# A change to a kernel

A Trainium2 kernel in raw Bass. Each change is traced through the code before it is run; then its result is given, and at the end why.

## The inputs

From the reference program:

~~~python
D_MODEL = 2048
BATCH = 1
SEQ = 256
DEPTH = 1
GRID_W = 64
CTX_LEN = 256
EPS = 1e-6
N_BRANCH = 3
N_MOD = 6
N_HEADS = 16
N_KV_HEADS = 4
HEAD_DIM = 128
GROUP = N_HEADS // N_KV_HEADS
ROPE_PAIRS = HEAD_DIM // 4
ROPE_THETA = 10000.0
Q_BLOCK = 128
Q_WIDTH = N_HEADS * HEAD_DIM
KV_WIDTH = N_KV_HEADS * HEAD_DIM
LRU_WIDTH = D_MODEL
LRU_BLOCKS = 16
LRU_BLOCK = LRU_WIDTH // LRU_BLOCKS
LRU_CONV = 4
LRU_C = 8.0
SC_WIDTH = D_MODEL
SC_CONV = 3
PEER_HEADS = 8
PEER_NKEYS = 128
PEER_EXPERTS = PEER_NKEYS * PEER_NKEYS
PEER_QDIM = 256
PEER_TOPK = 16
PEER_BLOCK = 64
IN_SPLITS = (Q_WIDTH, KV_WIDTH, KV_WIDTH, LRU_WIDTH, LRU_WIDTH, SC_WIDTH, SC_WIDTH, SC_WIDTH, N_BRANCH * D_MODEL)
IN_WIDTH = Q_WIDTH + 2 * KV_WIDTH + 2 * LRU_WIDTH + 3 * SC_WIDTH + N_BRANCH * D_MODEL
kernel_name = 'hybrid_dit_gqa_rglru_shortconv_peer'
~~~

The reference program's inputs, by name, type and shape:

~~~text
x: float32 [1, 256, 2048]
c: float32 [1, 2048]
ctx: float32 [1, 256, 2048]
c_ctx: float32 [2048]
w_mod: float32 [1, 2048, 12288]
b_mod: float32 [1, 12288]
norm_mix: float32 [1, 2048]
norm_ffn: float32 [1, 2048]
w_in: float32 [1, 2048, 19456]
q_norm: float32 [1, 128]
k_norm: float32 [1, 128]
lru_conv_w: float32 [1, 4, 2048]
lru_conv_b: float32 [1, 2048]
lru_wa: float32 [1, 2, 16, 128, 128]
lru_ba: float32 [1, 2, 2048]
lru_wx: float32 [1, 2, 16, 128, 128]
lru_bx: float32 [1, 2, 2048]
lru_lambda: float32 [1, 2, 2048]
sc_conv_w: float32 [1, 3, 2048]
sc_conv_b: float32 [1, 2048]
w_o_attn: float32 [1, 2048, 2048]
w_o_lru: float32 [1, 2048, 2048]
w_o_sc: float32 [1, 2048, 2048]
w_out: float32 [1, 2048, 2048]
peer_wq: float32 [1, 2048, 2048]
peer_k1: float32 [1, 8, 128, 128]
peer_k2: float32 [1, 8, 128, 128]
peer_u: float32 [1, 16384, 2048]
peer_v: float32 [1, 16384, 2048]
~~~

## The kernel

This version passes the check below. Parts that the changes do not touch are left out, as marked.

~~~python
import itertools
import numpy as np
import concourse.bass as bass
from concourse import mybir
from contextlib import ExitStack
F32 = mybir.dt.float32
F32R = mybir.dt.float32r
U32 = mybir.dt.uint32
ALU = mybir.AluOpType
ACT = mybir.ActivationFunctionType
AX = mybir.AxisListType
P = 128
D = 2048
KT = D // P
# ... lines 15 to 27 left out
RING = 4
# ... lines 29 to 53 left out
PW = _at
# ... lines 55 to 64 left out
    def __init__(self, sem, names, primed=False):
        self.sem, self.names, self.ahead, self.next = sem, list(names), len(names) if primed else 0, 0
# ... lines 67 to 74 left out
def build(nc, a_stream, a_params, a_consts, a_x, a_ctx, a_gates, a_gains, a_crow, a_wmod, a_bmod, a_gffn, a_keys, a_u, a_v, out):
    ctx = ExitStack()
    with ctx:
        m_dram = nc.dram_tensor("m_rows", [4, D], F32, kind="Internal").ap()
        m_flat = m_dram.rearrange("r (c n) -> (r c) n", n=P)
        def sem(name):
            return ctx.enter_context(nc.semaphore(name))
# ... lines 82 to 88 left out
        W = [sb(f"w{s}", s * HB, [P, HK, CW]) for s in range(RING)]
        R_SPLIT = RING * HB
# ... lines 91 to 105 left out
        R_C = 204800
        par = sb("par", R_C, [P, PW])
# ... lines 108 to 114 left out
        def pc(name, i=0, n=1):
            return par[:, PCOLS[name][0] + i:PCOLS[name][0] + i + n]
# ... lines 117 to 152 left out
        mcols = sb("mcols", R_D + 2240, [P, MT])
        mcb = sb("mcb", R_D + 2496, [P, MT])
        gcol = sb("gcol", R_D + 2752, [P, KT])
        fsq = sb("fsq", R_D + 2816, [P, 2, NW])
        kT = sb("kT", R_E, [P, KVH, 2 * T])
        vT = sb("vT", R_E + 8192, [P, 4, KVH * HD])
        o = R_BR
        kA = sb("kA", o, [P, 4, KVH * HD]); o += 8192
        kQ = sb("kQ", o, [P, 4, KVH * HD]); o += 8192
        kP = sb("kP", o, [P, 2, KVH * HD]); o += 4096
        cosk = sb("cosk", o, [P, 2, HD]); o += 1024
        sink = sb("sink", o, [P, 2, HD]); o += 1024
        gain = sb("gain", o, [P, 2, HD]); o += 1024
        kss = sb("kss", o, [P, 4 * KVH]); o += 64
        kri = sb("kri", o, [P, 4 * KVH]); o += 64
        o = R_HC
        qA = sb("qA", o, [P, 2, 4 * HD]); o += 4096
        qB = sb("qB", o, [P, 2, 4 * HD]); o += 4096
        pr = sb("pr", o, [P, 3, 2 * T]); o += 6144
        pT = sb("pT", o, [P, 2, 4, T]); o += 8192
        qT_ = sb("qT_", o, [P, 2, 4, T]); o += 8192
        peak = sb("peak", o, [P, 4]); o += 32
        bias_ = sb("bias", o, [P, 4]); o += 32
        psum_ = sb("psum", o, [P, 4]); o += 32
        pinv = sb("pinv", o, [P, 4]); o += 32
        qss = sb("qss", o, [P, 8]); o += 32
        qri = sb("qri", o, [P, 2, 8]); o += 64
        assert o <= R_HC + 32768
        cg = sb("cg", R_HC, [P, 2 * T])
        cu = sb("cu", R_HC + 2048, [P, 2, T + SC_TAPS - 1])
        cv = sb("cv", R_HC + 4128, [P, 2, T])
        cb = sb("cb", R_HC + 6176, [P, 2 * T])
        yf = pair("y", R_HC)
        x2 = sb("x2", R_HX, [P, 2, D])
        xm = sb("xm", R_E, [P, WIDE])
        hN = [sb(f"hN{t}", at, [P, D]) for t, at in enumerate((R_Y, R_HC + 24576))]
        hS = [sb(f"hS{t}", at, [P, D]) for t, at in enumerate((R_HX + 16384, R_HC + 16384))]
        hT = sb("hT", R_HC, [P, KT, T])
        NU, NV = 4, 8
        U = [sb(f"u{i}", R_HX + 16384 + 8192 * i, [P, D]) for i in range(NU)]
        WX = [sb(f"wx{s}", R_SPLIT + s * HB, [P, HK, CW]) for s in range(4)]
        V = [sb(f"v{i}", at, [P, D]) for i, at in enumerate(
            [R_Y + 16384, R_Y + 8192, 2 * HB, 3 * HB] + [R_SPLIT + 8192 * i for i in range(4)])]
        acc = sb("acc", R_HX + 16384 + 8192 * NU, [P, 2, D])
        WA = [sb(f"wa{s}", R_HX + 16384 + 8192 * NU + s * HB, [P, HK, CW]) for s in range(2)]
        m2r = sb("m2r", R_E + 16384, [P, D])
        m3r = sb("m3r", R_Y + 8192, [P, D])
        m4r = sb("m4r", R_BR, [P, D])
        gfr = sb("gfr", R_BR + 8192, [P, D])
        m5r = sb("m5r", R_HC + 16384, [P, D])
        o = R_Y + 24576
        keys = sb("keys", o, [P, 2, NKEYS]); o += 1024
        qT = sb("qT", o, [P, 3, 2, T]); o += 6144
        rep = sb("rep", o, [P, 2 * NKEYS]); o += 1024
        cand = sb("cand", o, [P, TOPK, TOPK]); o += 1024
        crep = sb("crep", o, [P, TOPK, TOPK]); o += 1024
        oh = sb("oh", o, [P, TOPK, TOPK]); o += 1024
        dg = sb("dg", o, [P, 4, P]); o += 2048
        tv = sb("tv", o, [P, 2, TOPK]); o += 128
        ti = sb("ti", o, [P, 2, TOPK], U32); o += 128
        tif = sb("tif", o, [P, 2, TOPK]); o += 128
        ts_ = sb("ts_", o, [P, TOPK]); o += 64
        tp = sb("tp", o, [P, TOPK], U32); o += 64
        tph = sb("tph", o, [P, 2, TOPK], U32); o += 128
        tpf = sb("tpf", o, [P, 2, TOPK]); o += 128
        te = sb("te", o, [P, 2, TOPK]); o += 128
        tn = sb("tn", o, [P, 8]); o += 32
        assert o <= R_E + 16384 + 3 * WIDE * 4
        o = R_D + 2848
        idx = sb("idx", o, [P, 2, 2, TOPK], U32); o += 256
        gate = sb("gate", o, [P, 2, TOPK]); o += 128
        dot = sb("dot", o, [P, 2, TOPK]); o += 128
        gw = sb("gw", o, [P, TOPK]); o += 64
        gs = sb("gs", o, [P, TOPK]); o += 64
        wt = sb("wt", o, [P, 2, TOPK]); o += 128
        assert o <= ARENA, o
        fst = sb("fst", R_D + 1184, [P, 8])
        junk2 = sb("junk2", R_E + 2048, [P, WIDE])
        ps = ctx.enter_context(nc.psum_tensor("ps", [P, 8, 2 * T], F32))
        arrived = [sem(f"arrived{s}") for s in range(RING)]
# ... lines 233 to 239 stand in the diff
        crow_in, brow_in, m_stored = sem("crow_in"), sem("brow_in"), sem("m_stored")
        rows_in = sem("rows_in")
        keys_in, stored = sem("keys_in"), sem("stored")
        wx_in = [sem(f"wx_in{s}") for s in range(4)]
        wa_in = [sem(f"wa_in{s}") for s in range(2)]
        u_in = [sem(f"u_in{i}") for i in range(NU)]
        v_in = [sem(f"v_in{i}") for i in range(NV)]
        A0 = Steps(sem("act_start"), ["sig", "ez"] + [f"ss{i}" for i in range(4)] + ["rt", "xn0", "xn1"])
        V0_ = Steps(sem("dve_start"), ["ones", "tiny", "eps", "st", "sh", "sl", "neg", "abs", "z2", "rz", "s", "s2", "q0"]
                    + [f"q{i}" for i in range(1, 8)] + ["s1", "mx", "sp", "c4", "c8", "rin"] + ["xn2", "xn3"])
        P0 = Steps(sem("pe_start"), [f"xT{k}" for k in range(KT)])
        MODS, MP = MOD_H // 4, 4
        FREED = (3, 4, 7, 8)
        mod_hi, mod_lo = sem("mod_hi"), sem("mod_lo")
        xt_copied = [sem("xt_dve"), sem("xt_act")]
        rows_copied, rows_turned = sem("rows_copied"), sem("rows_turned")
        VM = Steps(sem("dve_mod"), ["b0", "b1", "s0", "s1"])
        AH = Steps(sem("act_h"), ["vc", "hc", "hx"])
        VV = Steps(sem("dve_v"), ["x"])
        VH = Steps(sem("dve_h"), [f"lo_{w}" for w in "cx"])
        SIDES = (("c", hc, 0, 1), ("x", hx, T, 0))
        PL = Steps(sem("pe_lru"), [f"g{b}{d}{w}" for b in (0, 1) for d in (0, 1) for w in "ri"], primed=True)
        AD = Steps(sem("act_pad"), ["pad0", "pad1"], primed=True)
        AL = Steps(sem("act_lru"), ["gq"] + [w for b in (0, 1) for w in
                   [f"{w}{b}" for w in ("r0_", "i0_", "r1_", "i1_", "t0_", "t1_", "e0_", "e1_", "sq", "rc")] + ([] if b else ["gs"])], primed=True)
        VT = Steps(sem("dve_taps"), [f"tap{b}{k}" for b in (0, 1) for k in range(4)], primed=True)
        VL = Steps(sem("dve_lru"), [w for b in (0, 1) for w in [f"iu{b}"] + ([] if b else ["gp", "gx"])
                   + [f"{w}{b}" for w in ("n1", "n2", "a", "dq", "dr", "sf", "sc", "sx", "hs")] + ([] if b else ["gl"])
                   + [f"{w}{b}" for w in ("ly", "bh", "bl")]], primed=True)
        VZ = Steps(sem("dve_pad"), ["lru", "sc"])
        AO = [Steps(sem(f"act_out{b}"), ["sg"], primed=True) for b in range(3)]
        VO = [Steps(sem(f"dve_out{b}"), ["z"] + ["ya"] * (b > 0), primed=True) for b in range(3)]
        PY = Steps(sem("pe_y"), ["t"])
        AY = Steps(sem("act_y"), ["h0", "h1"])
        YL = Steps(sem("dve_y"), ["l0", "l1"])
        AC = Steps(sem("act_silu"), ["sig"])
        VY = Steps(sem("dve_silu"), ["s"])
        PT = Steps(sem("pe_mrows"), ["t"])
        VB = Steps(sem("dve_mrows"), ["b", "c", "g"])
        gains_in = sem("gains_in")
        k_squared, k_rooted, k_turned, k_stored, v_stored = (sem(f"k_{w}") for w in ("squared", "rooted", "turned", "stored", "values"))
        VK = Steps(sem("dve_keys"), ["ck", "sk0", "sk1", "cq", "sq0", "sq1", "ss", "rc", "n0", "g0", "n1", "g1"]
                   + [f"{w}{i}" for i in (2, 3) for w in ("n", "c", "s0", "s1", "a")])
        q_squared, q_rooted, q_turned, q_stored = (sem(f"q_{w}") for w in ("squared", "rooted", "turned", "stored"))
        VN = Steps(sem("dve_rope"), ["c0", "c1", "ss", "s00", "s01", "a0", "s10", "s11", "a1", "rc", "sc"])
        scored, p_turned, heads_done = sem("scored"), sem("p_turned"), sem("heads_done")
        exps_done, p_stored = sem("exps_done"), sem("p_stored")
        VQ = Steps(sem("dve_peaks"), ["mx", "nm"])
        VP = Steps(sem("dve_norms"), ["rs", "pn"])
        VH_ = Steps(sem("dve_heads"), ["hi", "lo"])
        AS = Steps(sem("act_sc"), ["cg0", "cg1"], primed=True)
        VS = Steps(sem("dve_sc"), [w for i in (0, 1) for w in [f"cu{i}"] + [f"k{k}{b}_{i}" for k in range(SC_TAPS) for b in (0, 1)] + [f"{w}{i}" for w in ("bg", "bh", "bl")]], primed=True)
        VW = Steps(sem("dve_wout"), [f"{w}{c}{t}" for c in (0, 1) for t in (0, 1) for w in ("m", "a")], primed=True)
        VF = Steps(sem("dve_ffn"), ["g1"] + [w for t in (0, 1) for w in (f"ss{t}", f"rc{t}", f"x{t}1", f"hm{t}", f"ha{t}")] + ["acc0"])
        first_half = sem("first_half")
        m5_masked, m5_spread, m5_in = sem("m5_masked"), sem("m5_spread"), sem("m5_in")
        AF = Steps(sem("act_ffn"), [f"sq{c}{t}" for c in range(NW - 1) for t in (0, 1)] + ["pre"]
                   + [w for t in (0, 1) for w in [f"sq{NW - 1}{t}", f"rt{t}", f"x{t}0"] + [f"h{k}_{t}" for k in range(KT)]])
        PF = Steps(sem("pe_ffn"), [f"t{k}_{t}" for t in (0, 1) for k in range(KT)])
        PQ = Steps(sem("pe_first"), ["a0", "b0", "b1"])
        VQ0 = Steps(sem("dve_first"), ["r0", "q0"])
        AQ0 = Steps(sem("act_first"), ["r1"])
        VI = Steps(sem("dve_indices"), ["ma0", "ia0", "mr0", "ma1", "ia1", "mr1", "cand", "ma2", "ia2", "mr2", "fi", "hi", "lo", "fp", "o1", "p1", "e1", "o2", "p2", "e2", "idx"])
        PR = Steps(sem("pe_route"), ["s0", "s1"])
        AR = Steps(sem("act_queries"), ["q"])
        AX_ = Steps(sem("act_gates"), ["ex0", "ex1"])
        top = [f"{w}{s}" for s in (0, 1) for w in ("ma", "ia", "mr", "mb", "ib")]
        VR = Steps(sem("dve_route"), [w + f"_{t}" for t in (0, 1) for w in top + ["cand", "ma2", "ia2", "mr2", "mb2", "ib2",
                   "fi", "nm", "hi", "lo", "fp", "o1", "p1", "e1", "o2", "p2", "e2", "idx", "rg", "gt"]])
        AG = Steps(sem("act_gelu"), ["sg0", "sg1"])
        AE = Steps(sem("act_experts"), [f"dg{t}{k}" for t in (0, 1) for k in range(TOPK)], primed=True)
        VE = Steps(sem("dve_experts"), [w for t in (0, 1) for w in [f"d{t}{k}" for k in range(TOPK)]
                   + [f"{w}{t}" for w in ("g1", "g2", "g3", "g4", "w")]], primed=True)
        VA = Steps(sem("dve_adds"), ["ac0", "ac1"], primed=True)
        PE_ = Steps(sem("pe_experts"), [f"v{t}{k}" for t in (0, 1) for k in range(TOPK)], primed=True)
        VX = Steps(sem("dve_last"), ["m", "o", "m1", "p1"] + [f"{w}{b}" for b in range(4) for w in "xo"])
        ON_DVE = (1, 3, 5, 7, 9, 11, 13)
        ON_PE = tuple(k for k in range(TOPK) if k not in ON_DVE)
        last_pe, last_dve, last_bank, last_dg = sem("last_pe"), sem("last_dve"), sem("last_bank"), sem("last_dg")
        def query_bank(h):
            return h if h < 4 else (4, 7)[h % 2]
        def last_used(k):
            return (last_dve, ON_DVE.index(k) + 1) if k in ON_DVE else (last_pe, ON_PE.index(k) + 1)
        PRIMED_V = [VT, VL] + VO + [VS, VW, VE, VA]
        PRIMED_A = [AD, AL] + AO + [AS, AE]
        PRIMED_P = [PL, PE_]
        block = ctx.enter_context(nc.Block())
        def apart(engine):
# ... lines 328 to 334 stand in the diff
                    .then_inc(arrived[s], 16)
            def by_pe(i0, i1):
                with sp.Fori(i0, i1) as i:
                    for s in range(RING):
                        sp.wait_ge(piece_used, i * (2 * RING) + 2 * (s - RING + 1))
                        load(i, s)
            for i in range(1, LRU0 // RING + 1):
                for s in (2, 0, 3, 1):
                    if s < 2:
                        sp.wait_ge(mod_lo, MP * (i - 1) + 2 * (s + 1))
                    else:
                        sp.wait_ge(piece_used, 8 * (i - 1) + 4 * s - 6)
                    sp.dma_start(W[s][:, :, :], a_stream[i * RING + s].rearrange("p (k n) -> p k n", n=CW)).then_inc(arrived[s], 16)
            with sp.Fori(LRU0 // RING + 1, WQ0 // RING + 1) as i:
                for s in range(RING):
                    sp.wait_ge(lo_done, i * (2 * RING) + 2 * (s - RING + 1 - LRU0))
                    load(i, s)
            sp.wait_ge(piece_used, 2 * WQ0 - 3)
            for s in range(4):
                sp.dma_start(WX[s][:, :, :], a_stream[WQ0 + 4 + s].rearrange("p (k n) -> p k n", n=CW)).then_inc(wx_in[s], 16)
            for h, of in ((4, 0), (6, 4), (7, 6)):
                for s in (0, 1):
                    sp.wait_ge(piece_used, 2 * (WQ0 + 2 * of + s + 1))
                    sp.dma_start(W[s][:, :, :], a_stream[WQ0 + 2 * h + s].rearrange("p (k n) -> p k n", n=CW)).then_inc(arrived[s], 16)
            sp.wait_ge(*VX.at(0, "o"))
            sp.wait_ge(v_in[NV - 1], PH * (2 * TOPK // NV) * 16)
            sp.dma_start(out[0], acc[:, 0, :]).then_inc(stored, 16)
            for b in range(4):
                sp.wait_ge(*VX.at(0, f"o{b}"))
                sp.dma_start(out[1][:, b * WIDE:(b + 1) * WIDE], acc[:, 1, b * WIDE:(b + 1) * WIDE]).then_inc(stored, 16)
            sp.wait_ge(stored, 80)
        @block.tensor
        def _(pe):
            for st_ in PRIMED_P:
                pe.sem_inc(st_.sem, st_.ahead)
            mm = nc.tensor.matmul
            def pieces(first, turn, per, p0, n):
                for p in range(p0, p0 + n):
                    pe.wait_ge(lo_done, turn * per + 2 * (first - LRU0) + p + 1)
                    yield (p - p0) * PIECE, wh[p % SPLITS], wl[p % SPLITS]
            def proj(first, turn, p0, outs, moving, per=8, part=range(4)):
                for p in part:
                    (k0, hi, lo), = pieces(first, turn, per, p0 + p, 1)
                    for kk in range(PIECE):
                        k = p * PIECE + kk
                        started = set()
                        for blk in (0, 1):
                            cols = slice(blk * P, (blk + 1) * P)
                            for w, parts in ((hi, (0, 1)), (lo, (0,))):
                                for i, src in enumerate(moving):
                                    bank, c0 = outs(blk, i)
                                    for part_ in parts:
                                        last = mm(ps[:, bank, c0:c0 + T], w[:, kk, cols], src[part_][:, k, :],
                                                  start=(k == 0 and bank not in started), stop=(k == KT - 1), skip_group_check=True)
                                        started.add(bank)
                    last.then_inc(piece_used, 1)
            def proj_both(first, turn, p0, banks, per=8, part=range(4)):
                for p in part:
                    (k0, hi, lo), = pieces(first, turn, per, p0 + p, 1)
                    for kk in range(PIECE):
                        k = p * PIECE + kk
                        for blk in (0, 1):
                            cols = slice(blk * P, (blk + 1) * P)
                            for n, (w, part_) in enumerate(((hi, 0), (hi, 1), (lo, 0))):
                                last = mm(ps[:, banks + blk, :].rearrange("p (s t) -> p s t", s=2), w[:, kk, cols], both[:, :, part_, k, :],
                                          start=(k == 0 and n == 0), stop=(k == KT - 1 and n == 2), skip_group_check=True)
                    last.then_inc(piece_used, 1)
            def tokens(first, turn, per, p0, outs, still):
                for p in range(4):
                    (k0, hi, lo), = pieces(first, turn, per, p0 + p, 1)
                    for kk in range(PIECE):
                        k = p * PIECE + kk
                        for t, (src, tile) in enumerate(still):
                            out_, first_in_bank = outs(t)
                            cols = slice(tile * P, (tile + 1) * P)
                            mm(out_, src[0][:, k, cols], hi[:, kk, :], start=(k == 0 and first_in_bank), stop=False, skip_group_check=True)
                            mm(out_, src[0][:, k, cols], lo[:, kk, :], start=False, stop=False, skip_group_check=True)
                            last = mm(out_, src[1][:, k, cols], hi[:, kk, :], start=False, stop=(k == KT - 1), skip_group_check=True)
                    last.then_inc(piece_used, 1)
            def wide(first, turn, per, p0, bank, src, part=range(8), still=None, free=True):
# ... lines 415 to 462 left out
            pe.wait_ge(par_in, 32)
# ... lines 464 to 674 left out
            def first_queries(k, t):
                q, kk = divmod(k, HK)
                if kk == 0 and t == 0:
                    pe.wait_ge(arrived[q], 16 * (WQ0 // RING + 1))
# ... lines 679 to 714 left out
            first_scores(1)
            def route(h):
                for q in (0, 1):
                    if h == 1:
                        w, in_, n = W[2 + q], arrived[2 + q], 16 * (WQ0 // RING + 1)
                    elif h < 4:
                        w, in_, n = WX[2 * h + q - 4], wx_in[2 * h + q - 4], 16
                    elif h == 5:
                        w, in_, n = WA[q], wa_in[q], 16
                    else:
                        w, in_, n = W[q], arrived[q], 16 * (WQ0 // RING + {4: 2, 6: 3, 7: 4}[h])
                    pe.wait_ge(in_, n)
                    if h > 5 and q == 0:
                        pe.wait_ge(*AR.at(h - 2, "q"))
                    for kk in range(HK):
                        k = q * HK + kk
                        for blk in (0, 1):
                            last = mm(ps[:, query_bank(h), blk * T:(blk + 1) * T], w[:, kk, blk * P:(blk + 1) * P], hT[:, k, :],
                                      start=(k == 0 and blk == 0), stop=(k == KT - 1), skip_group_check=True)
                    last.then_inc(piece_used, 2)
            def scores(h):
                pe.wait_ge(*AR.at(h, "q"))
                pe.wait_ge(*VR.at(h - 1, "ib1_1"))
                pe.wait_ge(keys_in, h * 16 + 16)
                for t in (0, 1):
                    for s in (0, 1):
                        last = mm(ps[:, 5 + t, s * NKEYS:(s + 1) * NKEYS], qT[:, h % 3, s, t * P:(t + 1) * P], keys[:, s, :],
                                  start=(s == 0), stop=True, skip_group_check=True)
                    last.then_inc(*PR.inc(f"s{t}"))
            def experts(h, t, scored=None):
                for k in range(TOPK):
                    n = t * TOPK + k
                    pe.wait_ge(v_in[n % NV], h * (2 * TOPK // NV * 16) + 16 * (n // NV + 1))
                    pe.wait_ge(*AE.at(h, f"dg{t}{k}"))
                    if k == 0:
                        pe.wait_ge(*(VA.at(h, "ac0") if t else VA.at(h - 1, "ac1")))
                    for b in range(4):
                        last = mm(ps[:, b, :], dg[:, k % 4, :], V[n % NV][:, b * 512:(b + 1) * 512],
                                  start=(k == 0), stop=(k == TOPK - 1))
                    last.then_inc(*PE_.inc(f"v{t}{k}"))
                    if scored is not None and k == TOPK // 2:
                        scores(scored)
            def last_half():
                pe.wait_ge(m5_in, 1)
                for j, k in enumerate(ON_PE):
                    n = TOPK + k
                    pe.wait_ge(v_in[n % NV], (PH - 1) * (2 * TOPK // NV * 16) + 16 * (n // NV + 1))
                    pe.wait_ge(last_dg, j + 1)
                    for b in range(4):
                        last = mm(ps[:, 4 + b, :], dg[:, j % 4, :], V[n % NV][:, b * 512:(b + 1) * 512], start=(j == 0), stop=(k == TOPK - 1))
                        if k == TOPK - 1:
                            last.then_inc(last_bank, 1)
                    if k < TOPK - 1:
                        last.then_inc(last_pe, 1)
            pe.wait_ge(*AF.at(0, f"h{KT - 1}_1"))
            route(1)
            route(2)
            scores(1)
            route(3)
            route(4)
            route(5)
            pe.wait_ge(*AR.at(3, "q"))
            def spread_m5():
                pe.wait_ge(*VR.at(PH - 1, "ib1_1"))
                pe.wait_ge(*AR.at(PH - 1, "q"))
                pe.wait_ge(m5_masked, 1)
                for b in range(4):
                    last = mm(ps[:, 4 + b, :], ones[0:MT, :], m5r[0:MT, b * WIDE:(b + 1) * WIDE], start=True, stop=True)
                last.then_inc(m5_spread, 1)
            for h in range(PH):
                if h == PH - 1:
                    spread_m5()
                experts(h, 0)
                if 6 <= h + 4 < PH:
                    route(h + 4)
                if h + 1 < PH:
                    experts(h, 1, h + 2 if h + 2 < PH else None)
            last_half()
        @block.scalar
        def _(act):
# ... lines 795 to 803 stand in the diff
                act.wait_ge(arrived[p // 2], 16 * (c + 1))
                if c:
                    act.wait_ge(piece_used, 8 * (c - 1) + FREED[p])
                fn(wh[m % SPLITS][:, :, :], W[p // 2][:, p % 2 * PIECE:(p % 2 + 1) * PIECE, :], ACT.Copy).then_inc(mod_hi, 1)
            def tiles(c):
                act.wait_ge(*VM.at(c, "s1"))
                for k in (2 * c, 2 * c + 1):
                    for w, to, at, v in SIDES:
                        x, scale, bias = xT[:, k, at:at + T], mcol[:, KT + k, v:v + 1], mcol[:, k, v:v + 1]
                        if w == "c":
                            fn(x, x, ACT.Identity, scale=scale, bias=bias).then_inc(*AH.inc("vc"))
                            act.wait_ge(*AH.at(k, "vc"))
                        else:
                            act.wait_ge(*VV.at(k, "x"))
                        fn(to[0][:, k, :], x, ACT.Copy).then_inc(*AH.inc("h" + w))
            for m in range(4):
                mod_split(m)
            act.dma_start(xs[:, 0:2, :], a_ctx.rearrange("(t p) d -> p t d", p=P)).then_inc(xs_in, 16)
            act.dma_start(xs[:, 2:4, :], a_x.rearrange("(t p) d -> p t d", p=P)).then_inc(xs_in, 16)
            act.wait_ge(*V0_.at(0, "abs"))
            fn(lm[2][:, :], lm[1][:, :], ACT.Exp, scale=-1.0).then_inc(*A0.inc("ez"))
            for m in range(4, 8):
                mod_split(m)
            act.wait_ge(xs_in, 32)
            for i in range(4):
                if i:
                    act.wait_ge(*A0.at(0, f"ss{i - 1}"))
                fn(junk[:, :], xs[:, i, :], ACT.Square, accum_out=ssq[:, i:i + 1]).then_inc(*A0.inc(f"ss{i}"))
                mod_split(8 + i)
            act.wait_ge(*A0.at(0, "ss3"))
            act.wait_ge(*V0_.at(0, "eps"))
            fn(rin0[:, :], ssq[:, :], ACT.Sqrt, scale=1.0 / D, bias=tiny[:, 1:2]).then_inc(*A0.inc("rt"))
            mod_split(12)
            act.wait_ge(*V0_.at(0, "rin"))
            for i in (0, 1):
                fn(xs[:, i, :], xs[:, i, :], ACT.Copy, scale=rin0[:, i:i + 1]).then_inc(*A0.inc(f"xn{i}"))
                mod_split(13 + i)
            mod_split(15)
            for k in range(1, KT, 2):
                act.wait_ge(*P0.at(0, f"xT{k}"))
                fn(xT[:, k, :], ps[:, 4 + k % 4, :], ACT.Copy).then_inc(xt_copied[1], 1)
            def split(first, turn, per, p, slots=None):
                s, q = (p // 2) % RING, p % 2
                act.wait_ge(arrived[s], turn * (per * 2) + 16 * ((first + p // 2) // RING + 1))
                if slots:
                    fn(slots[p - 12][:, :, :], W[s][:, q * PIECE:(q + 1) * PIECE, :], ACT.Copy).then_inc(hi_done, 1)
                    return
                act.wait_ge(piece_used, turn * per + (2 * first + p - SPLITS + 1))
                fn(wh[p % SPLITS][:, :, :], W[s][:, q * PIECE:(q + 1) * PIECE, :], ACT.Copy).then_inc(hi_done, 1)
            for c in range(4, MODS):
                for p in range(4):
                    mod_split(MP * c + p)
                for i in {4: (0, 1), 5: (2, 3), 6: (4, 5)}.get(c, ()):
                    tiles(i)
            split(LRU0, 0, 0, 0)
            split(LRU0, 0, 0, 1)
            tiles(MODS - 2)
            split(LRU0, 0, 0, 2)
            tiles(MODS - 1)
            split(LRU0, 0, 0, 3)
            act.wait_ge(*VZ.at(0, "lru"))
            act.dma_start(wg[:, :, :, :], a_gates[0].rearrange("p (b g n) -> p b g n", b=2, g=4)).then_inc(wg_in, 16)
            split(LRU0, 0, 0, AHEAD - 1)
            split(LRU0, 0, 0, 5)
            split(LRU0, 0, 0, 6)
            def pads(j, used):
                act.wait_ge(piece_used, used)
                for b in (0, 1):
                    act.wait_ge(*VT.at(j - 1, f"tap{b}3"))
                    fn(pad[:, b, :, LRU_TAPS // 2:LRU_TAPS // 2 + T], ps[:, b, :].rearrange("p (s t) -> p s t", s=2), ACT.Copy)\
                        .then_inc(*AD.inc(f"pad{b}"))
            pads(0, 2 * LRU0 + 4)
            split(LRU0, 0, 0, 7)
            def lru_turn(j, more):
                def gates(b):
                    for d in (0, 1):
                        for w, name in enumerate(("ba", "bx")):
                            act.wait_ge(*PL.at(j, f"g{b}{d}{'ri'[w]}"))
                            fn(ps[:, 3 + 2 * w + d, :], ps[:, 3 + 2 * w + d, :], ACT.Sigmoid,
                               bias=par[:, bass.ds(j * 2 + (PCOLS[name][0] + d * KT + b), 1)]).then_inc(*AL.inc(f"{'ri'[w]}{d}_{b}"))
# ... lines 884 to 1124 left out
            def turn(h):
                more = h + 1 < PH
                diagonals(h, 0, h + 1 if more else None)
                gelus(h, 1)
                if h + 4 < PH:
                    queries(h + 4)
                if h + 2 < PH:
                    load_keys(h + 2)
                if more:
                    diagonals(h, 1, h + 1)
                    gelus(h + 1, 0)
            act.wait_ge(piece_used, 2 * (WQ0 + 2))
            fn(dg[:, 2:4, :], ps[:, 3, 0:CW].rearrange("p (s n) -> p s n", s=2), ACT.Copy).then_inc(*AQ0.inc("r1"))
            act.wait_ge(*PQ.at(0, "b1"))
            fn(qT[:, 0, :, P:T], ps[:, 2, CW:2 * CW].rearrange("p (s n) -> p s n", s=2), ACT.Copy).then_inc(*AR.inc("q"))
            queries(1)
            load_keys(1)
            queries(2)
            gates(0, 1)
            queries(3)
            gelus(0, 0)
            for h in range(PH):
                turn(h)
            act.wait_ge(*VE.at(PH - 1, "w1"))
            for j, k in enumerate(ON_PE):
                act.wait_ge(*(last_used(ON_PE[j - 4]) if j >= 4 else PE_.at(PH - 1, f"v0{TOPK - 4 + j}")))
                fn(dg[:, j % 4, :], ident, ACT.Copy, scale=wt[:, 1, k:k + 1]).then_inc(last_dg, 1)
        @block.vector
        def _(dve):
            for st_ in PRIMED_V:
                dve.sem_inc(st_.sem, st_.ahead)
            tt, tsc, stt = nc.vector.tensor_tensor, nc.vector.tensor_scalar, nc.vector.scalar_tensor_tensor
            nc.vector.memset(ones[:, :], 1.0).then_inc(*V0_.inc("ones"))
            nc.vector.memset(tiny[:, 0:1], TINY).then_inc(*V0_.inc("tiny"))
            nc.vector.memset(tiny[:, 1:2], EPS).then_inc(*V0_.inc("eps"))
            dve.wait_ge(*A0.at(0, "sig"))
            tt(sT[:, :, :].rearrange("p k v -> p (k v)"), sig0[:, :], pc("c", 0, 2 * KT), ALU.mult).then_inc(*V0_.inc("st"))
            dve.wait_ge(*V0_.at(0, "st"))
            def low(first, turn, per, p, extra=False):
                s, q = (p // 2) % RING, p % 2
                dve.wait_ge(hi_done, turn * per + (2 * (first - LRU0) + p + 1))
                if extra:
                    tt(el[p - 12][:, :, :], W[s][:, q * PIECE:(q + 1) * PIECE, :], eh[p - 12][:, :, :].bitcast(F32), ALU.subtract).then_inc(lo_done, 1)
                    return
                tt(wl[p % SPLITS][:, :, :], W[s][:, q * PIECE:(q + 1) * PIECE, :], wh[p % SPLITS][:, :, :].bitcast(F32), ALU.subtract)\
                    .then_inc(lo_done, 1)
            def mod_low(m):
                c, p = divmod(m, MP)
                dve.wait_ge(mod_hi, m + 1)
                tt(wl[m % SPLITS][:, :, :], W[p // 2][:, p % 2 * PIECE:(p % 2 + 1) * PIECE, :], wh[m % SPLITS][:, :, :].bitcast(F32), ALU.subtract)\
                    .then_inc(mod_lo, 1)
            def mod_rows(c):
                if c >= 2:
                    dve.wait_ge(rows_turned, c - 1)
                dve.wait_ge(piece_used, 8 * c + 8)
                nc.vector.tensor_copy(mrow[0:4, c % 2, 0:CW], ps[0:4, 2 * (c % 2), 0:CW]).then_inc(rows_copied, 1)
                nc.vector.tensor_copy(mrow[0:2, c % 2, CW:2 * CW], ps[0:2, 2 * (c % 2) + 1, 0:CW]).then_inc(rows_copied, 1)
            def mod_cols(c):
                dve.wait_ge(rows_turned, c + 1)
                got = ps[:, 4, 0:8].rearrange("p (b v) -> p b v", v=4)
                shift, scale = mcol[:, 2 * c:2 * c + 2, :], mcol[:, KT + 2 * c:KT + 2 * c + 2, :]
                wide_ = lambda x: x.unsqueeze(2).to_broadcast([P, 2, 2])
                tt(shift, got[:, :, 0:2], wide_(pc("b_mod", 2 * c, 2)), ALU.add).then_inc(*VM.inc("b0"))
                stt(scale, ps[:, 4, 8:12].rearrange("p (b v) -> p b v", v=2), 1.0, wide_(pc("b_mod", KT + 2 * c, 2)), ALU.add, ALU.add).then_inc(*VM.inc("b1"))
                dve.wait_ge(*VM.at(c, "b1"))
                tt(shift, shift, got[:, :, 2:4], ALU.add).then_inc(*VM.inc("s0"))
                tt(scale, scale, wide_(pc("norm_mix", 2 * c, 2)), ALU.mult).then_inc(*VM.inc("s1"))
            def values_x(c):
                dve.wait_ge(*VM.at(c, "s1"))
                for k in (2 * c, 2 * c + 1):
                    x = xT[:, k, T:2 * T]
                    tsc(x, x, mcol[:, KT + k, 0:1], mcol[:, k, 0:1], ALU.mult, ALU.add).then_inc(*VV.inc("x"))
            def tile_lows(c):
                for k in (2 * c, 2 * c + 1):
                    for w, to, at, v in SIDES:
                        dve.wait_ge(*AH.at(k, "h" + w))
                        tt(to[1][:, k, :], xT[:, k, at:at + T], to[0][:, k, :].bitcast(F32), ALU.subtract).then_inc(*VH.inc("lo_" + w))
            nc.vector.tensor_copy(sS[:, :, 0:2], sT[:, :, :]).then_inc(*V0_.inc("sh"))
            dve.wait_ge(*V0_.at(0, "sh"))
            tt(sS[:, :, 2:4], sT[:, :, :], sS[:, :, 0:2].bitcast(F32), ALU.subtract).then_inc(*V0_.inc("sl"))
            for m in range(MP):
                mod_low(m)
            lam = pc("lam", 0, 2 * KT)
            tsc(lm[0][:, :], lam, -1.0, None, ALU.mult).then_inc(*V0_.inc("neg"))
            dve.wait_ge(*V0_.at(0, "neg"))
            tt(lm[1][:, :], lm[0][:, :], lam, ALU.max).then_inc(*V0_.inc("abs"))
            dve.wait_ge(*A0.at(0, "ez"))
            tsc(lm[3][:, :], lm[2][:, :], 2.0, None, ALU.add).then_inc(*V0_.inc("z2"))
            dve.wait_ge(*V0_.at(0, "z2"))
            nc.vector.reciprocal(lm[3][:, :], lm[3][:, :]).then_inc(*V0_.inc("rz"))
            dve.wait_ge(*V0_.at(0, "rz"))
            tt(lm[2][:, :], lm[2][:, :], lm[3][:, :], ALU.mult).then_inc(*V0_.inc("s"))
            dve.wait_ge(*V0_.at(0, "s"))
            tt(lm[3][:, :], lm[2][:, :], lm[2][:, :], ALU.mult).then_inc(*V0_.inc("s2"))
            dve.wait_ge(*V0_.at(0, "s2"))
            tsc(lm[4][:, :], lm[3][:, :], 1.0 / 17, None, ALU.mult).then_inc(*V0_.inc("q0"))
            for i in range(1, 8):
                dve.wait_ge(*V0_.at(0, f"q{i - 1}"))
                stt(lm[4][:, :], lm[4][:, :], 1.0 / (17 - 2 * i), lm[3][:, :], ALU.add, ALU.mult).then_inc(*V0_.inc(f"q{i}"))
            dve.wait_ge(*V0_.at(0, "q7"))
            stt(lm[4][:, :], lm[4][:, :], 1.0, lm[2][:, :], ALU.add, ALU.mult).then_inc(*V0_.inc("s1"))
            tsc(lm[5][:, :], lm[0][:, :], 0.0, None, ALU.max).then_inc(*V0_.inc("mx"))
            dve.wait_ge(*V0_.at(0, "mx"))
            stt(lm[5][:, :], lm[4][:, :], 2.0, lm[5][:, :], ALU.mult, ALU.add).then_inc(*V0_.inc("sp"))
            dve.wait_ge(*V0_.at(0, "sp"))
            tsc(cof[:, 0, :], lm[5][:, :], 4.0, None, ALU.mult).then_inc(*V0_.inc("c4"))
            tsc(cof[:, 1, :], lm[5][:, :], -8.0, None, ALU.mult).then_inc(*V0_.inc("c8"))
            mod_rows(0)
            for m in range(MP, 3 * MP):
                mod_low(m)
            mod_cols(0)
            mod_rows(1)
            dve.wait_ge(*A0.at(0, "rt"))
            nc.vector.reciprocal(rin0[:, :], rin0[:, :]).then_inc(*V0_.inc("rin"))
            dve.wait_ge(*V0_.at(0, "rin"))
            mod_low(3 * MP)
            for i in (2, 3):
                tsc(xs[:, i, :], xs[:, i, :], rin0[:, i:i + 1], None, ALU.mult).then_inc(*V0_.inc(f"xn{i}"))
                mod_low(3 * MP + i - 1)
            mod_low(3 * MP + 3)
            mod_cols(1)
            mod_rows(2)
            mod_rows(3)
            for k in range(0, KT, 2):
                dve.wait_ge(*P0.at(0, f"xT{k}"))
                nc.vector.tensor_copy(xT[:, k, :], ps[:, 4 + k % 4, :]).then_inc(xt_copied[0], 1)
            dve.wait_ge(xt_copied[1], KT // 2)
            dve.wait_ge(xt_copied[0], KT // 2)
            for c in range(4, MODS):
                for p in range(4):
                    mod_low(MP * c + p)
                if c == 4:
                    mod_cols(2)
                mod_cols(c - 1)
                for i in {4: (0, 1), 5: (2, 3), 6: (4, 5)}.get(c, ()):
                    values_x(i)
                for i in {5: (0, 1), 6: (2, 3), 7: (4, 5)}.get(c, ()):
                    tile_lows(i)
                if c < MODS - 1:
                    mod_rows(c)
            values_x(MODS - 2)
            low(LRU0, 0, 0, 0)
            low(LRU0, 0, 0, 1)
            mod_rows(MODS - 1)
            tile_lows(MODS - 2)
            mod_cols(MODS - 1)
            values_x(MODS - 1)
            low(LRU0, 0, 0, 2)
            tile_lows(MODS - 1)
            low(LRU0, 0, 0, 3)
            dve.wait_ge(*VH.at(KT - 1, "lo_x"))
            nc.vector.memset(pad[:, :, :, :], 0.0).then_inc(*VZ.inc("lru"))
            def taps(j, b):
                dve.wait_ge(*AD.at(j, f"pad{b}"))
                dve.wait_ge(*PL.at(j - 1, f"g{b}1i"))
                dve.wait_ge(*VL.at(j - 1, f"iu{b}"))
                uv = ub[:, b, :].rearrange("p (s t) -> p s t", s=2)
                for k in range(LRU_TAPS):
                    wk = par[:, bass.ds(j * 2 + (PCOLS["lru_w"][0] + k * KT + b), 1)]
                    if k == 0:
                        tsc(uv, pad[:, b, :, 0:T], wk, par[:, bass.ds(j * 2 + (PCOLS["lru_b"][0] + b), 1)],
                            ALU.mult, ALU.add).then_inc(*VT.inc(f"tap{b}0"))
                    else:
                        dve.wait_ge(*VT.at(j, f"tap{b}{k - 1}"))
                        stt(uv, pad[:, b, :, k:k + T], wk, uv, ALU.mult, ALU.add).then_inc(*VT.inc(f"tap{b}{k}"))
            def driven(j, b):
# ... lines 1291 to 1417 left out
            dve.wait_ge(par_in, 32)
# ... lines 1419 to 1541 left out
            for i in range(NCH // 2):
                for w in (0, 1):
# ... lines 1544 to 1553 left out
                    for k in range(SC_TAPS):
                        if k:
                            dve.wait_ge(*VS.at(i, f"k{k - 1}1_{w}"))
                        for b in (0, 1):
                            wk = par[:, bass.ds(i * 4 + (PCOLS["sc_w"][0] + k * KT + 2 * w + b), 1)]
                            if k == 0:
                                tsc(cv[:, b, :], cu[:, b, 0:T], wk, par[:, bass.ds(i * 4 + (PCOLS["sc_b"][0] + 2 * w + b), 1)],
# ... lines 1561 to 1575 left out
            def beside(j):
                if j == 1:
# ... lines 1578 to 1581 left out
                    tt(mcb[:, :], mcols[:, :], pc("b_rest", 0, MT), ALU.add).then_inc(*VB.inc("c"))
                    dve.wait_ge(*VB.at(0, "c"))
                    stt(gcol[:, :], mcb[:, 2 * KT:3 * KT], 1.0, pc("norm_ffn", 0, KT), ALU.add, ALU.mult).then_inc(*VB.inc("g"))
# ... lines 1585 to 1942 left out
~~~

## The check

Each version is built for the chip and then run in the instruction-level simulator with its race detector on. The run must end, and the outputs must be finite and agree with the reference within bounds. A version can fail by a data race, a semaphore race, a deadlock, NaN or inf, wrong values, a read of memory that it has not written, or a refusal by the build. The simulator fills memory that was never written with NaN and refuses most reads of bytes that still belong to an earlier tile. The race detector takes semaphore waits and drains, with what follows from them, as order. Queue order serves between TensorE's matmuls and transposes, except in the row-tile case below; on another engine it does not order a compute instruction's write after an earlier compute instruction's read, whatever the distance. It also counts as data races, when nothing orders them, two engines on one PSUM bank and 32-partition quadrant, reads included; two matmuls from different row tiles of one tiling mode into one bank and quadrant; and two Pool instructions in which different Q7 cores both read or both write the same 16 partitions, the cores being counted from each operand's start partition. A wait on an engine's compute instruction covers its earlier compute instructions. Most reads of SBUF or PSUM bytes last written under another tensor's name are refused, padding included.

## Change 1, to the kernel above

~~~diff
--- before.py
+++ after.py
@@ -233,7 +233,7 @@
         piece_used = sem("piece_used")
         hi_done, lo_done = sem("hi_done"), sem("lo_done")
         apart_count = [sem("apart_dve"), sem("apart_pool")]
-        par_in, xs_in = sem("par_in"), sem("xs_in")
+        c_in, par_in, xs_in = sem("c_in"), sem("par_in"), sem("xs_in")
         wg_in, x2_in, m_in = sem("wg_in"), sem("x2_in"), sem("m_in")
         mr_in = [sem(f"mr_in{i}") for i in range(NM)]
         products_done, m2_in = sem("products_done"), sem("m2_in")
@@ -328,7 +328,7 @@
             engine.sem_inc(apart_count[engine is nc.gpsimd], 1)
         @block.sync
         def _(sp):
-            for s in range(RING):
+            for s in (2, 0, 3, 1):
                 sp.dma_start(W[s][:, :, :], a_stream[s].rearrange("p (k n) -> p k n", n=CW)).then_inc(arrived[s], 16)
             def load(i, s):
                 sp.dma_start(W[s][:, :, :], a_stream[bass.ds(i * RING + s, 1), :, :].rearrange("o p (k n) -> (o p) k n", n=CW))\
@@ -795,9 +795,10 @@
             for st_ in PRIMED_A:
                 act.sem_inc(st_.sem, st_.ahead)
             fn = nc.scalar.activation
-            act.dma_start(par[:, :], a_params).then_inc(par_in, 16)
+            act.dma_start(pc("c", 0, 2 * KT), a_params[:, 0:2 * KT]).then_inc(c_in, 16)
+            act.dma_start(par[:, 2 * KT:PW], a_params[:, 2 * KT:PW]).then_inc(par_in, 16)
             act.dma_start(con[:, :], a_consts).then_inc(par_in, 16)
-            act.wait_ge(par_in, 32)
+            act.wait_ge(c_in, 16)
             fn(sig0[:, :], pc("c", 0, 2 * KT), ACT.Sigmoid).then_inc(*A0.inc("sig"))
             def mod_split(m):
                 c, p = divmod(m, MP)
~~~

### Trace

1. The diff, hunk by hunk.
   - Semaphores: a new `c_in` joins `par_in` and `xs_in`.
   - Sync queue: the first four loads of `W[s]` go out in order 2, 0, 3, 1, each still incrementing its own `arrived[s]` by 16.
   - Scalar queue: the single DMA of `par` becomes two. One fills `pc("c", 0, 2 * KT)` on `c_in`; the other fills columns `2 * KT:PW` on `par_in`. The constants DMA still increments `par_in`. The wait before the Sigmoid becomes `c_in >= 16`.

2. Load order. Slot s receives `a_stream[s]` whichever order issues it, and `arrived[s]` reaches 16 once per slot. The refill loop already runs `for s in (2, 0, 3, 1)` for i = 1 onwards, with waits on `mod_lo` or `piece_used`. Could the first consumer, `mod_split(0)`, wait on something unissued? It does `act.wait_ge(arrived[p // 2], 16 * (c + 1))`, and none of the four first loads has a wait before it. The order cannot block. With c = 0 and p in 0..3, `mod_split` reads slots 0 and 1; in the refills slots 2 and 3 have thresholds `8 * (i - 1) + 4 * s - 6`, unchanged. The slots are disjoint HB-sized buffers, so order has no aliasing effect.

3. Coverage of `par`. `pc("c", 0, 32)` is `par[:, PCOLS["c"][0] : +32]`, with KT = 16. The source is `a_params[:, 0:32]`. The two halves tile `par` exactly if "c" starts at column 0. The PCOLS table lies in the left-out lines up to `PW = _at`, so its order is not printed; the slice `a_params[:, 0:2 * KT]` agrees only with an offset of 0. Nothing printed contradicts that, and the width 2 * KT matches `pc("c", 0, 2 * KT)` in the Sigmoid.

4. `par_in` totals. Before: par 16 plus con 16 = 32. After: the rest of par 16 plus con 16 = 32. The printed waits are `pe.wait_ge(par_in, 32)` and `dve.wait_ge(par_in, 32)`. Both remain reachable and need both DMAs in full, so partial completions of the two cannot fool a wait for the full sum.

5. Now the vector engine: who waits before its first parameter read? Its stream opens with three memsets, then `dve.wait_ge(*A0.at(0, "sig"))`, then `tt(sT..., sig0[:, :], pc("c", 0, 2 * KT), ALU.mult)`. Column block c is covered: Sigmoid waited on `c_in`, and "sig" follows it, so the order is transitive.

6. Next read on that engine: `lam = pc("lam", 0, 2 * KT)` and `tsc(lm[0][:, :], lam, -1.0, None, ALU.mult)`. These columns lie in the DMA that now increments only `par_in`. Which waits precede it? `V0_.at(0, "st")`, `V0_.at(0, "sh")`, and in `mod_low(m)` for m = 0..3, `dve.wait_ge(mod_hi, m + 1)`. `mod_hi` comes from scalar copies that waited on `arrived[...]` and, after the change, only on `c_in`. The old chain was scalar `par_in >= 32` → sig → vector; that link is gone.

7. Is `dve.wait_ge(par_in, 32)` earlier? In the printed order it follows the `taps`/`driven` definitions and a left-out stretch at 1291 to 1417, after `def driven(j, b):`. The vector prologue from `memset(ones)` to `memset(pad)` is printed whole and contains no `par_in` wait. Could that later line sit in a helper called in the prologue? The prologue calls only `mod_low`, `mod_rows`, `mod_cols`, `values_x`, `tile_lows` and `low`, all printed without it.

8. Could a tensor wait order it indirectly? `pe.wait_ge(par_in, 32)` stands in the tensor stream, between left-out lines. Vector takes a result of tensor work first in `mod_rows(0)`, by `dve.wait_ge(piece_used, 8)`, which comes after the whole lm chain. `mod_low(0..3)` depends on no tensor semaphore. `mod_split` with c = 0 skips its `piece_used` wait. Thus nothing before the `lam` read carries `par_in`. DMA issue order on the scalar queue is no help: the Trainium skill's DMA page says two DMAs on one queue are not ordered in completion.

9. The same applies to `tt(lm[1]..., lm[0], lam, ALU.max)`. Later reads such as `pc("b_mod", ...)` in `mod_cols(0)` come after `piece_used` and are covered through the tensor engine's wait if it precedes that work. Scalar `con` readers (`ident`) come late and are reached through tensor results.

10. Weighing. The DMA write of `par[:, 32:PW]` and the vector read of `lam` are unordered on every schedule, so the race detector should flag them. The scalar engine issues this DMA before the Sigmoid, and the vector read follows "sig", so the missing order is likely the first fault. The forecast is a data race on the `lam` columns of `par`.

Verdict before the run: it fails with a data race (chance of passing: 4 in 100).

### Result

The version failed with a data race.

~~~text
RaceCondition: Single-core race (core 0)
READ(par_73) without proper synchronization with prior op WRITE(par_73) that updates par_in to 16, but this READ only waited on par_in >= 0. The prior op is SDMA packets on HWDGE queue of Activation (qActDynamicHW) engines 0,1,2,3,4,5,6,7,8,9,10,11,12,13,14,15 (#1 on engine 0).
Prior Instruction I-7561 : ACT DMACopy out=[dt.float32@par_73_set+32:[[400, 128], [1, 368]]] in=[dt.float32@in_params_set+32:[[400, 128], [1, 368]]] queue=qActDynamicHW mode=Copy oob_is_err=True cce_op=AluOpType.bypass single_packet=False ant_dge_precooked=True  update:S[par_in]+=16
Current Instruction I-10024 : DVE TensorScalarPtr out=[dt.float32@lm0_87_set:[[32, 128], [1, 32]]] in=[dt.float32@par_73_set+224:[[400, 128], [1, 32]], -1] op0=AluOpType.mult reverse0=False op1=AluOpType.bypass reverse1=False apply_transpose=False is_tensor_scalar_addr=False is_scalar_tensor_tensor=False is_tensor_tensor_scan=False negate_second_output=False  update:S[dve_start]++1
  Fil
~~~

## Trying a fix

Step 6 already found this fault. The message names `par_73`: the ACT DMA I-7561 writes 368 columns from 32, and the DVE `TensorScalarPtr` I-10024 reads 32 from 224, the `lam` block, having waited only for `par_in >= 0`. The read needs its own `par_in >= 32`.

~~~diff
--- before.py
+++ after.py
@@ -1206,4 +1206,5 @@
             for m in range(MP):
                 mod_low(m)
+            dve.wait_ge(par_in, 32)
             lam = pc("lam", 0, 2 * KT)
             tsc(lm[0][:, :], lam, -1.0, None, ALU.mult).then_inc(*V0_.inc("neg"))
~~~

The new wait orders both `par_in` DMAs, 16 + 16, before the `lam` read and every later vector read of `par`. The scalar engine issues both without waiting on the vector engine, so no deadlock arises. The message confirms that 32 + 368 fills the 400 columns. The remaining risk is a left-out reader of `par` or `con` on the scalar or Pool engine that relied on the removed wait; the printed scalar readers follow tensor or vector results. Chance of passing: 91 in 100.

The patched version passed the check.

The run confirms that the wait closes the fault and that the left-out readers hold; the patched version was not run on a chip. It cures the fault, and the Sigmoid still starts on `c_in`. The wait covers more than the read needs: `lam` also waits for `con`, which shares `par_in`. The read did not need a wait of its own: a scalar `par_in >= 32` between the Sigmoid and the first `mod_split` would also serve, since the read follows `mod_hi`. "the printed scalar readers follow tensor or vector results" misses the Sigmoid, which follows `c_in`.

## Why change 1 failed

Before the change `act.wait_ge(par_in, 32)` stood before the Sigmoid, and "sig" carried that order to the vector engine. The deciding rule comes from the Trainium skill's DMA page: data has landed only once the full completion increment has arrived. A chip has no such order after the change either and can read stale parameters; the intervening work may often hide it.

The trace in hindsight. The forecast was right. Step 6 decided it, and step 8 closed the indirect route through `piece_used`.

One side remark in step 2 is too wide: "for i = 1 onwards". The order 2, 0, 3, 1 holds for `range(1, LRU0 // RING + 1)`; the following `Fori` goes through `range(RING)`.

Step 3 left open whether "c" starts at column 0, because the PCOLS table is left out. The message shows the second write starting at +32, and the patched version, which passes with the same slices, makes offset 0 likely. Step 9 left the position of the tensor wait conditional; in the patched version the vector engine's own wait covers its later parameter reads.

To carry over. When one DMA is split and the first consumer's wait is narrowed to the first part, list every reader of the second part, on the same engine or another, that relied on that wait directly or through a chain, and find for each a wait on the second part's semaphore, either its own or one that it is ordered after.
